# A change to a kernel

A Trainium2 kernel in Tile. Each change is traced through the code before it is run; then its result is given, and at the end why.

## The inputs

From the reference program:

~~~python
D_MODEL = 1024
BATCH = 1
SEQ = 128
DEPTH = 2
DEC_BATCH = 1
DEC_SEQ = 512
PAST_LEN = 128
GRID_W = 64
D_MIX = 1024
Q_BLK = 128
ROPE_BASE = 10000.0
NORM_EPS = 1e-6
NEG_INF = -1e30
F32 = jnp.float32
W_A = 256
H_A = 4
N_A = 64
LORA_W = 64
LORA_A = 64
GN_EPS = 64e-5
W_B = 256
H_B = 4
KV_B = 2
G_B = 2
HD_B = 64
WINDOW = 128
W_C = 256
NB_C = 4
BS_C = 64
CONV_W = 4
C_RG = 8.0
W_D = 256
H_D = 4
DQ_D = 32
HD_D = 64
PROJ_SIZES = (W_A, W_A, W_A, LORA_W, LORA_A, W_A,
              H_B * HD_B, KV_B * HD_B, KV_B * HD_B, W_B,
              W_C, W_C,
              H_D * 2 * DQ_D, H_D * 2 * DQ_D, H_D * HD_D, W_D)
P_TOTAL = 3456
kernel_name = 'hybrid_diffusion_prefix_step'
~~~

The reference program's inputs, by name, type and shape:

~~~text
x_prompt: float32 [1, 128, 1024]
x_sample: float32 [1, 512, 1024]
c: float32 [1, 1024]
cache_win_k: float32 [1, 2, 128, 2, 64]
cache_win_v: float32 [1, 2, 128, 2, 64]
cache_diff_k: float32 [1, 2, 128, 4, 2, 32]
cache_diff_v: float32 [1, 2, 128, 4, 64]
state_rwkv: float32 [1, 2, 2, 4, 64, 64]
state_lru: float32 [1, 2, 2, 256]
c_ctx: float32 [1024]
w_mod: float32 [2, 1024, 3072]
b_mod: float32 [2, 3072]
g_pre: float32 [2, 1024]
g_post: float32 [2, 1024]
w_in: float32 [2, 1024, 3456]
w_out: float32 [2, 1024, 1024]
rwkv_w0: float32 [2, 2, 256]
rwkv_w_up: float32 [2, 2, 64, 256]
rwkv_a0: float32 [2, 2, 256]
rwkv_a_up: float32 [2, 2, 64, 256]
rwkv_k_k: float32 [2, 256]
rwkv_k_a: float32 [2, 256]
rwkv_r_k: float32 [2, 4, 64]
rwkv_gn_g: float32 [2, 256]
rwkv_gn_b: float32 [2, 256]
win_sink: float32 [2, 4]
lru_conv_w: float32 [2, 4, 256]
lru_conv_b: float32 [2, 256]
lru_wa: float32 [2, 2, 4, 64, 64]
lru_ba: float32 [2, 2, 256]
lru_wx: float32 [2, 2, 4, 64, 64]
lru_bx: float32 [2, 2, 256]
lru_lambda: float32 [2, 2, 256]
diff_lambda: float32 [2, 4, 32]
diff_subln_g: float32 [2, 64]
~~~

## The kernel

This version passes the check below. Parts that the changes do not touch are left out, as marked.

~~~python
import itertools
import math
from contextlib import ExitStack, contextmanager
import numpy as np
import concourse.bass as bass
import concourse.tile as tile
from concourse import mybir
F32 = mybir.dt.float32
F32R = mybir.dt.float32r
I32 = mybir.dt.int32
AF = mybir.ActivationFunctionType
ALU = mybir.AluOpType
AX = mybir.AxisListType
PSUM = bass.MemoryType.PSUM
L = 2
D = 1024
T = 640
NT = 5
KC = 8
NCH = 10
EPS = 1e-6
C_ID = 0
C_AT = 128
C_WM = C_AT + 256
C_IND = C_WM + 256
C_SEL = C_IND + 2
C_C64 = C_SEL + 2
C_S64 = C_C64 + 256
C_C32 = C_S64 + 256
C_S32 = C_C32 + 128
C_EYE = C_S32 + 128
NCONST = C_EYE + 64
_o = 0
PCOL = {}
for _n, _w in [("gpre", 8), ("gpost", 8), ("bmod", 24), ("kk", 2), ("ka", 2), ("w0", 4), ("a0", 4), ("rk", 2),
               ("cw", 8), ("cb", 2), ("ba", 4), ("bx", 4), ("lam", 4), ("h0", 4), ("sub", 1),
               ("dl", 128), ("sink", 4)]:
    PCOL[_n] = _o
    _o += _w
NPAR = _o
DECAY = math.exp(-0.5)
U = 1280
SLOTS = {"HA": 4, "HB": 4, "WP": 3.2, "WQ": 3.2, "ZA": 4, "K": 4, "KPP": 0.2, "F": 14.2}
N_RAW = 2
RAW = 1024
f = lambda *us: tuple(("F", u) for u in us)
M_H = (("HA", 0), ("HB", 0))
M_WC = ((("WP", 0), ("WP", 1.6)), (("WQ", 0), ("WQ", 1.6)))
M_WF = ((("WP", 0), ("WP", 0.8)), (("WP", 1.6), ("WP", 2.4)))
M_SV, M_T1 = ("F", 0), f(13.2, 13.4, 13.6)
M_KF, M_RF, M_KK, M_WA = ("K", 0), ("K", 1), ("K", 2), ("K", 3)
M_TMO = 8
M_DQ = f(10, 11, 9)
M_ST = f(*(10 + 0.2 * k for k in range(10)))
M_LORA, M_SEG = ("F", 13.8), ("K", 3.5)
M_PT = (("ZA", 0), ("ZA", 0.5), ("ZA", 1), ("ZA", 1.5), ("ZA", 2), ("ZA", 2.5))
M_KR = (f(2, 3), f(4, 5))
M_AT = ("ZA", 0)
M_BKT = (f(4, 5), (("K", 0), ("K", 1)))
M_BK = (f(10, 11), f(6, 7))
M_KT = (("F", 6), ("K", 2))
M_X, M_IT, M_Z = (("F", 7), ("WQ", 2)), ((("KPP", 0), ("F", 7.8)), (("KPP", 0), ("WQ", 2.8))), (("F", 7), ("WQ", 2))
M_N = M_NT = f(12, 6)
M_NS, M_Y = (("WQ", 0), ("WQ", 2)), ("WQ", 1)
M_S, M_FIN = (("K", 2), ("K", 0)), ("K", 0.8)
M_SQ, M_GN, M_BON = ("WQ", 2), ("K", 2.4), ("WQ", 0)
M_MIX = (("K", 3), None, ("F", 12), ("F", 7))
M_EW = f(10, 10.4, 10.8, 11.2)
M_PK, M_CK, M_CKH, M_KPP = ("F", 13.2), ("WQ", 3), ("F", 13.95), ("KPP", 0)
M_QP, M_KP = (("ZA", 0), ("ZA", 2)), (("ZA", 1), ("ZA", 3))
M_E = (("K", 1), ("K", 1.5), ("F", 6), ("F", 6.5))
M_DSQ = ("F", 13.2)
M_CX, M_CV, M_LT, M_LH, M_LW = ("F", 2), ("F", 3.02), f(4.04, 4.54, 5.04) + (("K", 0),), ("K", 0.5), ("K", 2)
M_MS = ((("WQ", 0), ("WQ", 1)), (("HA", 0), ("HA", 1)), (("HA", 2), ("HA", 3)), (("HB", 0), ("HB", 1)))
M_WA_ = [("WP", 0), ("WP", 0.8), ("WP", 1.6), ("WP", 2.4), ("HB", 2), ("HB", 2.8)]
M_WB = [("ZA", 0), ("ZA", 0.8), ("ZA", 1.6), ("ZA", 2.4)]
M_YO = f(2, 2.8, 3.6, 4.4, 5.2)
M_GP = f(10, 11)
M_PX, M_HF = f(12, 12.8), f(8, 8.4, 9, 9.4)
M_X0, M_XN0, M_HF0, M_S80 = f(8, 8.8, 9.6, 10.4, 11.2), f(0, 0.8, 1.6, 2.4, 3.2), f(13, 13.4), f(12.8, 13.8)
M_MW0 = [("ZA", 0.8 * k) for k in range(5)] + [("K", 0.8 * k) for k in range(5)] + [("F", 4 + 0.8 * k) for k in range(5)]
del f
HP = 2000
E_BANKS = (6, 1), (2,), (7,)
CUT = 22
GATE = {0: (1, 0), 1: (1, 1), 2: (3, 0), 3: (3, 1), 6: (2, 0), 7: (2, 1), 13: (0, 0), 14: (0, 1)}
def _consts():
    c = np.zeros((128, NCONST), np.float32)
    c[:, C_ID:C_ID + 128] = np.eye(128, dtype=np.float32)
    s = (np.arange(128) % 64)[:, None]
    t = np.arange(64)[None]
    c[:, C_AT:C_AT + 256] = np.concatenate([s < t, s <= t, s > t, s >= t], 1)
    p = np.arange(128)
    c[:, C_WM:C_WM + 128] = np.where(p[None] >= p[:, None], 0.0, -1e30)
    c[:, C_WM + 128:C_WM + 256] = np.where(p[None] <= p[:, None], 0.0, -1e30)
    c[:, C_EYE:C_EYE + 64] = np.concatenate([np.eye(64), np.eye(64)], 0)
    c[:, C_IND] = p < 64
    c[:, C_IND + 1] = p >= 64
    for r in range(2):
        c[r::32, C_SEL + r] = 1.0
    tok = np.arange(512)
    pos = [(tok // 64).astype(np.float32), (tok % 64).astype(np.float32)]
    for dim, co, so in ((64, C_C64, C_S64), (32, C_C32, C_S32)):
        q = dim // 4
        inv = (np.float32(10000.0) ** (-np.arange(0, dim // 2, 2, dtype=np.float32) / np.float32(dim // 2))).astype(np.float32)
        cs, sn = [], []
        for ps in pos:
            ang = ps[:, None] * inv[None]
            cs += [np.cos(ang), np.cos(ang)]
            sn += [-np.sin(ang), np.sin(ang)]
        cs = np.concatenate(cs, 1).astype(np.float32)
        sn = np.concatenate(sn, 1).astype(np.float32)
        for i in range(4):
            c[:, co + i * dim:co + (i + 1) * dim] = cs[i * 128:(i + 1) * 128]
            c[:, so + i * dim:so + (i + 1) * dim] = sn[i * 128:(i + 1) * 128]
    return c
def _perm_gk(n0):
    i = np.arange(256).reshape(2, 2, 64)
    return n0 + i.transpose(1, 0, 2).reshape(-1)
TMC = 6
FMT = 15
def _col_order():
    r = np.arange
    ar, ak, av, wa, ag, bq, bk, bg, cx, cg, dq, dk, dv, dg = (
        0, 256, 512, 768, 896, 1152, 1408, 1664, 1920, 2176, 2432, 2688, 2944, 3200)
    tm = np.concatenate([r(bk, bk + 256), _perm_gk(bq), r(dk, dk + 256), r(dv, dv + 256), r(dq, dq + 256), r(av, av + 256)])
    fm = np.concatenate([_perm_gk(bg), r(dg, dg + 256), r(cx, cx + 256), r(cg, cg + 256),
                         r(ak, ak + 256), r(wa, wa + 128), r(ar, ar + 256), r(ag, ag + 256)])
    return tm, fm
def prepare(inp):
    f = lambda n: np.asarray(inp[n], np.float32)
    o = {}
    o["consts"] = _consts()
    o["x0"] = np.concatenate([f("x_sample")[0], f("x_prompt")[0]], 0)
    cc = np.stack([f("c")[0], f("c_ctx")], -1)
    o["cvec"] = np.ascontiguousarray(cc.reshape(KC, 128, 2).transpose(1, 0, 2))
    tm, fm = _col_order()
    w = f("w_in")
    def chunks(w, n):
        a = w.reshape(L, KC, 128, -1, n)
        return np.ascontiguousarray(a.transpose(0, 3, 2, 1, 4))
    o["w_tm"] = chunks(w[:, :, tm], 256)
    o["w_fm"] = chunks(w[:, :, fm], 128)
    rows = np.concatenate([np.arange(256), _perm_gk(256), np.arange(512, 1024)])
    o["w_o"] = chunks(f("w_out")[:, rows], 256)
    k = np.arange(D).reshape(KC, 1, 128)
    cols = np.concatenate([np.concatenate([k, D + k], 1).reshape(-1), 2 * D + np.arange(D)])
    o["w_m"] = chunks(f("w_mod")[:, :, cols], 256)
    par = np.zeros((L, 128, NPAR), np.float32)
    def put(n, a):
        par[:, :, PCOL[n]:PCOL[n] + a.shape[2]] = a
    fmv = lambda a: a.reshape(L, -1, 128).transpose(0, 2, 1)
    put("gpre", fmv(f("g_pre")))
    put("bmod", fmv(f("b_mod")))
    put("gpost", fmv(f("g_post")))
    put("kk", fmv(f("rwkv_k_k")))
    put("ka", fmv(f("rwkv_k_a")))
    put("w0", fmv(f("rwkv_w0").reshape(L, 512)))
    put("a0", fmv(f("rwkv_a0").reshape(L, 512)))
    put("rk", fmv(f("rwkv_r_k").reshape(L, 256)))
    put("cw", fmv(f("lru_conv_w").reshape(L, 1024)))
    put("cb", fmv(f("lru_conv_b")))
    put("ba", fmv(f("lru_ba").reshape(L, 512)))
    put("bx", fmv(f("lru_bx").reshape(L, 512)))
    put("lam", fmv(f("lru_lambda").reshape(L, 512)))
    put("h0", fmv(f("state_lru")[0].reshape(L, 512)))
    put("sub", np.tile(f("diff_subln_g"), (1, 2))[:, :, None])
    put("dl", np.broadcast_to(f("diff_lambda").reshape(L, 1, 128), (L, 128, 128)))
    sk = f("win_sink").reshape(L, 2, 2).transpose(0, 2, 1).reshape(L, 1, 4)
    put("sink", np.broadcast_to(sk, (L, 128, 4)))
    o["par"] = par
    o["rows"] = np.concatenate([f("rwkv_gn_g"), f("rwkv_gn_b")], 1)
    o["lora"] = np.ascontiguousarray(np.concatenate([f("rwkv_w_up"), f("rwkv_a_up")], 2).transpose(0, 2, 1, 3))
    lw = np.stack([f("lru_wa"), f("lru_wx")], 2)
    lw = lw.reshape(L, 2, 2, 2, 2, 64, 64).transpose(0, 4, 5, 1, 2, 3, 6)
    o["lruw"] = np.ascontiguousarray(lw.reshape(L, 128, 8, 64))
    st = f("state_rwkv")[0].reshape(L, 2, 2, 2, 64, 64)
    o["s0"] = np.ascontiguousarray(st.transpose(0, 3, 5, 1, 2, 4).reshape(L, 128, 4, 64))
    o["cwk"] = np.ascontiguousarray(f("cache_win_k")[0].reshape(L, 128, 128).transpose(0, 2, 1))
    o["cwv"] = np.ascontiguousarray(f("cache_win_v")[0].reshape(L, 128, 128))
    dk = f("cache_diff_k")[0].reshape(L, 128, 8, 32).transpose(0, 3, 2, 1)
    o["cdk"] = np.ascontiguousarray(np.concatenate([dk, dk, dk], 1))
    o["cdv"] = np.ascontiguousarray(f("cache_diff_v")[0].reshape(L, 128, 256))
    return o
OUTS = {"y": (T, D), "nwk": (L, 128, 128), "nwv": (L, 128, 128), "ndk": (L, 128, 256), "ndv": (L, 128, 256),
        "nsr": (L, 128, 4, 64), "nsl": (L, 128, 4)}
def finish(r):
    y = r["y"]
    sr = r["nsr"].reshape(L, 2, 64, 2, 2, 64).transpose(0, 3, 4, 1, 5, 2).reshape(1, L, 2, 4, 64, 64)
    sl = r["nsl"].reshape(L, 128, 2, 2).transpose(0, 2, 3, 1).reshape(1, L, 2, 256)
    c = np.ascontiguousarray
    return (c(y[512:])[None], c(y[:512])[None],
            r["nwk"].reshape(1, L, 128, 2, 64), r["nwv"].reshape(1, L, 128, 2, 64),
            r["ndk"].reshape(1, L, 128, 4, 2, 32), r["ndv"].reshape(1, L, 128, 4, 64), c(sr), c(sl))
class Net:
    def __init__(self, tc, es, I, O, dbg=None):
        self.tc, self.nc, self.I, self.O = tc, tc.nc, I, O
        self.dbg = dbg or {}
        nc = tc.nc
        self.V, self.A, self.G, self.P = nc.vector, nc.scalar, nc.gpsimd, nc.tensor
        self.pool = es.enter_context(tc.tile_pool(name="sb", bufs=1))
        self.ps = es.enter_context(tc.tile_pool(name="ps", bufs=1, space=PSUM))
        self.dram = es.enter_context(tc.tile_pool(name="dr", bufs=1, space=bass.MemoryType.DRAM))
        self.slots = {}
        self.banks = self.ps.tile([128, 8, 512], F32, name="banks")
        self.n = 0
        self.rot = {}
        self.sm_tag = "sm"
        self.t_banks = (4, 5)
    def sb(self, shape, tag, bufs=1, dt=F32):
        self.n += 1
        return self.pool.tile(list(shape), dt, tag=tag, bufs=bufs, name=f"{tag}_{self.n}")
    def new(self, *slots, dt=F32):
        for k in slots:
            self.n += 1
            self.slots[k] = dt, self.pool.tile([128, round(SLOTS[k] * U)], dt, tag=k, bufs=1, name=f"{k}_{self.n}")
    def at(self, place, shape, dt=F32):
        has, tile = self.slots[place[0]]
        o, n = round(place[1] * U), math.prod(shape[1:])
        assert o + n <= round(SLOTS[place[0]] * U), (place, shape)
        v = tile[0:shape[0], o:o + n]
        if dt != has:
            v = v.bitcast(dt)
        if len(shape) > 2:
            ax = "abcdef"[:len(shape) - 1]
            v = v.rearrange(f"p ({' '.join(ax)}) -> p {' '.join(ax)}", **dict(zip(ax, shape[1:])))
        return v
    def turn(self, key, places):
        k = self.rot.get(key, 0)
        self.rot[key] = k + 1
        return places[k % len(places)]
    def sm(self, shape, dt=F32):
        return self.sb(shape, self.sm_tag, 16 if self.sm_tag == "sm" else 12, dt)
    def psv(self, v, shape):
        v = v[0:shape[0], 0:math.prod(shape[1:])]
        if len(shape) > 2:
            ax = "abcdef"[:len(shape) - 1]
            v = v.rearrange(f"p ({' '.join(ax)}) -> p {' '.join(ax)}", **dict(zip(ax, shape[1:])))
        return v
    def bank(self, b, shape):
        return self.psv(self.banks[:, b, :], shape)
    def pair(self, b, shape=None):
        v = self.banks[:, b:b + 2, :]
        return v if shape is None else self.psv(v.rearrange("p a b -> p (a b)"), shape)
    def pg(self, shape):
        return self.bank(self.turn("g", (0, 1)), shape)
    def pt(self, shape):
        return self.bank(self.turn("t", self.t_banks), shape)
    def pr(self, shape):
        return self.bank(self.turn("r", self.r_banks), shape)
    def prp(self):
        return self.pair(self.turn("rp", self.r_pairs))
    def pp(self):
        return self.pair(self.turn("p", (4, 6)))
    def mm(self, out, lhsT, rhs, start=True, stop=True):
        self.P.matmul(out, lhsT, rhs, start=start, stop=stop)
    def dump(self, name, ap):
        if name in self.dbg:
            self.nc.sync.dma_start(self.dbg[name], ap)
    def rsqrt(self, out, x, scale, eps):
        V = self.V
        n = x.shape[-1]
        v, w, y = (self.sm([128, n]) for _ in range(3))
        V.tensor_scalar(v, x, scale, eps, op0=ALU.mult, op1=ALU.add)
        V.tensor_scalar(y.bitcast(I32), v.bitcast(I32), -0.5, float(0x5F3759DF), op0=ALU.mult, op1=ALU.add)
        V.tensor_scalar(w, v, -0.5, None, op0=ALU.mult)
        for it in range(3):
            q = self.sm([128, n])
            if n == 1:
                V.scalar_tensor_tensor(q, y, y, w, op0=ALU.mult, op1=ALU.mult)
            else:
                V.tensor_tensor(q, y, y, op=ALU.mult)
                V.tensor_tensor(q, q, w, op=ALU.mult)
# ... lines 274 to 277 left out
    def setup(self):
        nc, I = self.nc, self.I
        cv = self.sb([128, KC, 2], "cv")
        nc.sync.dma_start(cv, I["cvec"])
        self.c = self.sb([128, NCONST], "const")
        nc.sync.dma_start(self.c, I["consts"])
        self.ident = self.c[:, C_ID:C_ID + 128]
        self.cs = self.sb([128, KC, 32], "cs")
        self.G.memset(self.cs, 0.0)
        th = self.sb([128, KC, 2], "th")
        self.A.activation(th, cv, AF.Tanh, scale=0.5)
        h = self.sb([128, KC, 2], "th2")
        self.V.scalar_tensor_tensor(h, th, 1.0, cv, op0=ALU.add, op1=ALU.mult)
        self.V.tensor_scalar(self.cs[:, :, 0:2], h, 0.5, None, op0=ALU.mult)
        self.xd = self.dram.tile([T, D], F32, name="xd")
    def params(self, l):
        nc, I = self.nc, self.I
        p = self.sb([128, NPAR], "par", 2)
        nc.sync.dma_start(p, I["par"][l])
        return lambda n, j=0, w=1: p[:, PCOL[n] + j:PCOL[n] + j + w]
    def layer_weights(self, l):
        nc, I = self.nc, self.I
        self.lora = self.at(M_LORA, [128, 2, 256])
        nc.sync.dma_start(self.lora, I["lora"][l])
# ... lines 302 to 314 left out
    def mod_columns(self, s):
        ps = self.pg([128, 2, 2])
        for j in range(2):
            self.mm(ps[:, j, :], s[:, 128 * j:128 * j + 128], self.c[:, C_SEL:C_SEL + 2])
        return ps
    def modulation(self, l, par, start=False):
        V = self.V
        gmul, gadd = self.mod[l]
        for k in range(KC):
            self.mark("modulation")
            ps = self.mod_columns(self.mod_chunk(l, k, start))
            V.tensor_scalar(gadd[:, k, :], ps[:, 0, :], par("bmod", k), None, op0=ALU.add)
            t = self.sb([128, 2], "smm", 2)
            V.tensor_scalar(t, ps[:, 1, :], par("bmod", 8 + k), 1.0, op0=ALU.add, op1=ALU.add)
            V.tensor_scalar(gmul[:, k, :], t, par("gpre", k), None, op0=ALU.mult)
            yield
    def gates(self, l, par):
        gg = self.gg
        for i in range(4):
            self.mark("modulation")
            ps = self.mod_columns(self.mod_chunk(l, KC + i, False))
            for j in range(2):
                k = 2 * i + j
                self.V.tensor_scalar(gg[:, k, :], ps[:, j, :], par("bmod", 16 + k), par("gpost", k), op0=ALU.add, op1=ALU.mult)
            yield
    def mod_tiles(self, l):
        self.mod[l] = self.sb([128, KC, 2], "gmul", 2), self.sb([128, KC, 2], "gadd", 2)
    def gate_rows(self):
        self.gp = [self.at(u, [128, 1024]) for u in M_GP]
        for st in range(2):
            for q in range(2):
                ps = self.pg([128, 512])
                for k in range(4):
                    self.mm(ps[:, 128 * k:128 * k + 128], self.gg[:, 4 * q + k, st:st + 1].to_broadcast([128, 128]), self.ident)
                self.A.activation(self.gp[st][:, 512 * q:512 * q + 512], ps, AF.Copy)
    def norm(self, x, xn):
        ss = self.sm([128, 1])
        self.A.activation(xn, x, AF.Square, accum_out=ss)
        r = self.sm([128, 1])
        self.rsqrt(r, ss, 1.0 / D, EPS)
        self.V.tensor_scalar(xn, x, r, None, op0=ALU.mult)
    def modulate(self, i, xn, mod, places):
# ... lines 357 to 359 left out
        for q in range(2):
# ... lines 361 to 364 left out
            for k in range(4):
                kk = 4 * q + k
                self.A.activation(h[:, k, :], ps[:, k, :], AF.Identity,
                                  bias=gadd[:, kk, st:st + 1], scale=gmul[:, kk, st:st + 1])
            self.split(self.hhi[:, 4 * q:4 * q + 4, tk], self.hlo[:, 4 * q:4 * q + 4, tk], h)
    def split(self, hi, lo, x, eng=None):
        if eng == "act":
            self.A.activation(hi, x, AF.Copy)
        else:
            self.G.tensor_scalar(hi, x, 1.0, 0.0, op0=ALU.mult, op1=ALU.add)
        self.V.tensor_tensor(lo, x, hi.bitcast(F32), op=ALU.subtract)
    def raw(self):
        self.n += 1
        return self.pool.tile([128, RAW], F32, tag="raw", bufs=N_RAW, name=f"raw_{self.n}")
    def weight(self, pieces, hi, lo):
        for src, sel in pieces:
            k, n = src.shape[1:]
            w = self.raw()[:, 0:k * n].rearrange("p (k n) -> p k n", n=n)
            self.nc.sync.dma_start(w, src)
            self.split(sel(hi), sel(lo), w, "act")
        return hi, lo
    def w256(self, src):
        places = self.turn("wc", M_WC)
        if self.slots["WQ"][0] != F32R:
            places = M_WC[0]
        if isinstance(src, list):
            n = 128 * len(src)
            pieces = [(a, lambda t, j=j: t[:, :, 128 * j:128 * j + 128]) for j, a in enumerate(src)]
        else:
            n = 256
            pieces = [(src[:, 4 * j:4 * j + 4, :], lambda t, j=j: t[:, 4 * j:4 * j + 4, :]) for j in range(2)]
        return self.weight(pieces, *(self.at(u, [128, KC, n], F32R) for u in places))
    def w128(self, src):
        return self.weight([(src, lambda t: t)], *(self.at(u, [128, KC, 128], F32R) for u in self.turn("wf", M_WF)))
    def gemm_tm(self, ps, ahi, alo, w):
        hi, lo = w
        n = len(ahi)
        for k in range(n):
            self.mm(ps, ahi[k], hi[k], start=k == 0, stop=False)
            self.mm(ps, ahi[k], lo[k], start=False, stop=False)
            self.mm(ps, alo[k], hi[k], start=False, stop=k == n - 1)
    def gemm_fm(self, ps, w, j, half):
        hi, lo = w
        s = slice(320 * half, 320 * half + 320)
        c = slice(128 * j, 128 * j + 128)
        for k in range(KC):
            self.mm(ps, hi[:, k, c], self.hhi[:, k, s], start=k == 0, stop=False)
            self.mm(ps, hi[:, k, c], self.hlo[:, k, s], start=False, stop=False)
            self.mm(ps, lo[:, k, c], self.hhi[:, k, s], start=False, stop=k == KC - 1)
    def t1(self, shape):
        return self.at(self.turn("t1", M_T1), shape)
    def rope(self, E, dst, x, i, nh, dim, co, so):
        c = self.c
        cs = c[:, co + i * dim:co + (i + 1) * dim].unsqueeze(1).to_broadcast([128, nh, dim])
        sn = c[:, so + i * dim:so + (i + 1) * dim].rearrange("p (g t s) -> p g t s", g=2, t=2)
        t1 = dst.rearrange("p (h d) -> p h d", d=dim)
        t2 = self.t1([128, 2, nh, 2, dim // 4])
        E.tensor_tensor(t1, x.rearrange("p (h d) -> p h d", d=dim), cs, op=ALU.mult)
        xs = x.rearrange("p (h g t s) -> p t h g s", g=2, t=2, s=dim // 4)
        ds = dst.rearrange("p (h g t s) -> p t h g s", g=2, t=2, s=dim // 4)
        for t in range(2):
            E.tensor_tensor(t2[:, t], xs[:, 1 - t], sn[:, :, t, :].unsqueeze(1).to_broadcast([128, nh, 2, dim // 4]), op=ALU.mult)
            E.tensor_tensor(ds[:, t], ds[:, t], t2[:, t], op=ALU.add)
    def tm_alloc(self, l):
        I, nc = self.I, self.nc
# ... lines 430 to 434 left out
        self.qkv = self.dram.tile([3, 128, NT, 256], F32, tag="qkv", bufs=2, name=f"qkv_{self.n}")
        self.SV = self.at(M_SV, [128, NT, 2, 4, 64])
        ctx = self.sb([128, 2, 128], "ctx")
# ... lines 438 to 440 left out
    def tm_chunk(self, l, ch):
        w = [[t[:, k, :] for k in range(KC)] for t in self.w256(self.I["w_tm"][l, ch])]
        later = None
        for i in (4, 0, 1, 2, 3):
            self.mark("tm_chunk")
            tk = slice(i * 128, i * 128 + 128)
            ps = self.pg([128, 256])
            self.gemm_tm(ps, [self.hhi[:, k, tk] for k in range(KC)], [self.hlo[:, k, tk] for k in range(KC)], w)
            if later:
                later()
# ... lines 451 to 465 left out
            def rest():
                pt = self.pt([128, 128])
                self.P.transpose(pt, r, self.ident)
                A.activation(self.kT[:, i * 128:i * 128 + 128], pt, AF.Copy)
# ... lines 470 to 476 left out
            def rest():
                pt = self.pt([128, 2, 128])
                for g in range(2):
                    self.P.transpose(pt[:, g, :], r[:, 128 * g:128 * g + 128], self.ident)
                A.activation(self.qT[:, :, tk], pt, AF.Copy)
# ... lines 482 to 503 left out
    def fm(self, l, ts, w):
        for j, t in enumerate(ts):
            for half in range(2):
                ps = self.pg([128, 320])
                self.gemm_fm(ps, w, j, half)
                self.fm_evac(l, t, half, ps)
    def fm_evac(self, l, t, half, ps):
        A, V = self.A, self.V
# ... lines 512 to 526 left out
        elif t in (4, 5):
            if t == 4 and half == 0:
                self.cx = self.at(M_CX, [128, 2, 646])
                self.G.memset(self.cx, 0.0)
            m = t - 4
# ... lines 532 to 549 left out
    def window_probs(self, i, g):
        V, A = self.V, self.A
# ... lines 552 to 581 left out
    def window_values(self, i, g, n, lo, hi, e, s, es):
        V, A, P = self.V, self.A, self.P
# ... lines 584 to 618 left out
    def diff_lam(self, l, lam_init):
        V, A = self.V, self.A
        pr = self.at(M_CKH, [128, 2, 32])
        dl = self.par("dl", 0, 128).rearrange("p (a b c) -> p a b c", a=2, b=2)
        V.tensor_tensor(pr, dl[:, :, 0, :], dl[:, :, 1, :], op=ALU.mult)
        sm = self.sm([128, 2])
        V.reduce_sum(sm, pr, axis=AX.X)
        A.activation(sm, sm, AF.Exp)
        d = self.sm([128, 1])
        V.tensor_tensor(d, sm[:, 0:1], sm[:, 1:2], op=ALU.subtract)
        self.nlam = self.sb([128, 1], "nlam")
        V.tensor_scalar(self.nlam, d, -1.0, -lam_init, op0=ALU.mult, op1=ALU.add)
    def diff_pack(self, l, h):
        A, V, G, P = self.A, self.V, self.G, self.P
# ... lines 633 to 656 left out
        raw = self.at(M_CK, [96, 2, 128])
# ... lines 658 to 663 left out
    def diff_probs(self, h, i, qp, kp, kpp):
        V, A = self.V, self.A
# ... lines 666 to 669 left out
        sums = self.sm([128, 2])
        e = [self.at(self.turn("e", M_E), [128, 2, 320]) for m in range(2)]
        for m in range(2):
            ps = self.pair(4 + 2 * m)
# ... lines 674 to 680 left out
    def diff_values(self, h, i, e, sums):
        V, A, P = self.V, self.A, self.P
# ... lines 683 to 704 left out
    def diff(self, l, lam_init):
        V, G, P = self.V, self.G, self.P
        self.mark("diff")
        self.diff_lam(l, lam_init)
        self.dqt, self.dkt, self.dv = (self.at(u, [128, NT, 256]) for u in M_DQ)
        for j, t in enumerate((self.dqt, self.dkt, self.dv)):
            self.nc.sync.dma_start(t, self.qkv[j])
        self.dr0 = self.sb([128, 2, 2 * NT], "dr0")
        self.dvc = self.sb([128, 256], "ctx")
        self.nc.sync.dma_start(self.dvc, self.I["cdv"][l])
        self.dy = self.dqt
        last = None
        packs = self.diff_pack(l, 0)
        for h in range(4):
            for i in (4, 0, 1, 2, 3):
                self.mark("diff")
                u = self.diff_probs(h, i, *packs)
                if last:
                    self.diff_values(*last)
                last = u
                if h == 2 and i == 0:
                    self.diff_out(0, lam_init)
                if i == 2 and h < 3:
                    nxt = self.diff_pack(l, h + 1)
                yield
            packs = nxt
        self.mark("diff")
        self.diff_values(*last)
        self.diff_out(1, lam_init)
    def diff_out(self, m, lam_init):
        V, G, P = self.V, self.G, self.P
# ... lines 736 to 753 left out
    def lru(self, l):
        V, A, G = self.V, self.A, self.G
        self.mark("lru")
        cx = self.cx
        lruw = self.at(M_LW, [128, 8, 64])
        self.nc.sync.dma_start(lruw, self.I["lruw"][l])
        y = self.at(M_CV, [128, 2, 646])
        for m in range(2):
            V.tensor_scalar(y[:, m, 2:645], cx[:, m, 2:645], self.par("cw", 4 + m), self.par("cb", m),
# ... lines 763 to 782 left out
        sp4 = self.sb([128, 4], "sp4")
        V.tensor_scalar(sp4, sp2, 4.0, None, op0=ALU.mult)
        hb = self.sb([128, 8], "hb")
# ... lines 786 to 788 left out
        for m in range(2):
            h0 = self.at(M_LH, [128, T])
            for d in range(2):
                j = 2 * d + m
                t0_, t1_, a, q = (self.at(u, [128, T]) for u in M_LT)
                th = [t0_, t1_]
                for gate in range(2):
# ... lines 796 to 831 left out
    def rwkv_norm(self):
        V, A, G, P = self.V, self.A, self.G, self.P
# ... lines 834 to 867 left out
    def rwkv_pre(self, d):
        V, A, G = self.V, self.A, self.G
# ... lines 870 to 880 left out
        for m in range(2):
# ... lines 882 to 902 left out
            KR = self.KR[d, m] = self.at(M_KR[d][m], [128, NCH, 2, 64])
# ... lines 904 to 910 left out
            BK = self.bk[d, m] = self.at(M_BK[d][m], [128, NT, 4, 64])
# ... lines 912 to 920 left out
    def rwkv_mats(self, d):
        V = self.V
        AT = self.AT[d] = self.at(M_AT, [128, 2, NT, 4, 128])
# ... lines 924 to 935 left out
    def rwkv_ends(self, d):
        A, G, P = self.A, self.G, self.P
# ... lines 938 to 948 left out
    def rwkv_keys(self, d):
        A, P, AT, SV = self.A, self.P, self.AT[d], self.SV
        KT = self.KT = self.at(M_KT[d], [128, NT, 4, 64])
# ... lines 952 to 970 left out
    def rwkv_inv(self, d):
        V, A, G, nc = self.V, self.A, self.G, self.nc
        AT = self.AT[d]
        self.n += 1
        xd, nd, ntd = (self.dram.tile([80, 32, 32], F32, tag=f"inv{k}", bufs=2, name=f"inv{k}_{self.n}") for k in range(3))
# ... lines 976 to 980 left out
        X, N = self.at(M_X[d], [80, 32, 32]), self.at(M_N[d], [80, 32, 32])
# ... lines 982 to 984 left out
        for j in (range(31, 0, -1) if d == 0 else range(31)):
# ... lines 986 to 989 left out
            for cs, e in parts:
                n = cs.stop - cs.start
                if n > 0:
                    E = (G, V)[e]
# ... lines 994 to 1000 left out
        NT_ = self.at(M_NT[d], [128, 20, 32])
# ... lines 1002 to 1028 left out
    def step(self, d, c):
        return c if d == 0 else (7 - c if c < 8 else 17 - c)
    def rwkv_solve(self, d):
        V, A, G, P = self.V, self.A, self.G, self.P
        AT, KT, SV = self.AT[d], self.KT, self.SV
        NS = self.NS[d] = self.at(M_NS[d], [128, NCH, 2, 64])
# ... lines 1035 to 1038 left out
        for i0 in range(0, NT, 2):
# ... lines 1040 to 1062 left out
            for m in range(2):
                KR = self.KR[d, m][:, 2 * i0:2 * i0 + 2 * n].rearrange("q (i p) a t -> q p i a t", p=2)
# ... lines 1065 to 1086 left out
    def rwkv_chain(self, l):
        V, A, G, nc = self.V, self.A, self.G, self.nc
        S = self.S = [self.at(u, [128, 8, 2, 64]) for u in M_S]
        s0 = self.I["s0"][l].rearrange("p (d m) i -> p d m i", d=2)
        fin = self.at(M_FIN, [128, 2, 2, 64])
        for d in range(2):
            nc.sync.dma_start(S[d][:, 0], s0[:, d])
# ... lines 1094 to 1111 left out
            V.tensor_tensor(fin[:, d], ps[:, d], self.NS[d][:, 9 - d], op=ALU.add)
        nc.sync.dma_start(self.O["nsr"][l], fin.rearrange("p d m i -> p (d m) i"))
    def rwkv_read(self, l):
        V = self.V
        for i0, n in ((0, 4), (4, 1)):
            ps = self.prp().rearrange("q a (i m t) -> q a i m t", i=4, m=2)
            for i in range(i0, i0 + n):
                for hp in range(2):
                    for m in range(2):
                        rw = slice(64 * hp, 64 * hp + 64)
                        for p in range(2):
                            c = 2 * i + p
                            o = ps[64 * p:64 * p + 64, hp, i - i0, m, :]
                            if i < 4:
                                self.mm(o, self.KR[0, m][rw, c, 1, :], self.S[0][rw, self.step(0, c), m, :], start=True, stop=False)
                                self.mm(o, self.KR[1, m][rw, c, 1, :], self.S[1][rw, self.step(1, c), m, :], start=False, stop=True)
                            else:
                                d = 1 - p
                                self.mm(o, self.KR[d, m][rw, c, 1, :], self.NS[d][rw, 8 + d, m, :])
            yt = self.Y[:, i0:i0 + n, :].rearrange("p i (m h e) -> p i m h e", m=2, h=2)
            for hp in range(2):
                V.tensor_tensor(yt[:, :, :, hp, :], yt[:, :, :, hp, :], ps[:, hp, 0:n], op=ALU.add)
    def rwkv_out(self, l):
        V, A, G, P, nc = self.V, self.A, self.G, self.P, self.nc
        gn = self.at(M_GN, [128, 512])
        nc.sync.dma_start(gn, self.I["rows"][l, 0:512].partition_broadcast(128))
        gb = lambda o: gn[:, o:o + 256].unsqueeze(1).to_broadcast([128, NT, 256])
        bon = self.at(M_BON, [128, NT, 4, 64])
        for p in range(2):
            rw = slice(64 * p, 64 * p + 64)
            G.tensor_tensor(bon[rw], self.SV[rw, :, p], self.bon[rw].rearrange("p (i h) -> p i h", h=4).unsqueeze(3)
                            .to_broadcast([64, NT, 4, 64]), op=ALU.mult)
        bon = bon.rearrange("p i h e -> p i (h e)")
        G.tensor_tensor(bon, bon, gb(256), op=ALU.add)
        y = self.Y
        yv = y.rearrange("p i (h d) -> p (i h) d", d=64)
        bc = lambda z: z.unsqueeze(2).to_broadcast([128, 20, 64])
        mu = self.sm([128, 20])
        V.reduce_sum(mu, yv, axis=AX.X)
        V.tensor_scalar(mu, mu, 1.0 / 64, None, op0=ALU.mult)
        V.tensor_tensor(yv, yv, bc(mu), op=ALU.subtract)
        sq = self.at(M_SQ, [128, 20, 64])
        A.activation(sq, yv, AF.Square)
        ss = self.sm([128, 20])
        V.reduce_sum(ss, sq, axis=AX.X)
        rs = self.sm([128, 20])
        self.rsqrt(rs, ss, 1.0 / 64, 64e-5)
        V.tensor_tensor(yv, yv, bc(rs), op=ALU.mult)
        V.tensor_tensor(y, y, gb(0), op=ALU.mult)
        V.tensor_tensor(y, y, bon, op=ALU.add)
        for i in range(NT):
            pt = self.pr([128, 2, 128])
            for m in range(2):
                P.transpose(pt[:, m, :], y[:, i, 128 * m:128 * m + 128], self.ident)
            mx = self.mix[0][:, :, i * 128:(i + 1) * 128]
            V.scalar_tensor_tensor(mx, pt, 0.5, mx, op0=ALU.mult, op1=ALU.mult)
    def split_mix(self, b):
        hi, lo = (self.at(u, [128, 2, T], F32R) for u in M_MS[b])
        self.split(hi, lo, self.mix[b])
        return [hi[:, 0], hi[:, 1]], [lo[:, 0], lo[:, 1]]
    def w_out(self, l, n, b, place):
        hi, lo = (self.at((place[0], place[1] + u), [128, 2, 256], F32R) for u in (0, 0.4))
        return self.weight([(self.I["w_o"][l, n][:, 2 * b:2 * b + 2, :], lambda t: t)], hi, lo)
    def out_rest(self, l):
        mh, ml = [], []
        for b in (1, 2, 3):
            h, o = self.split_mix(b)
            mh, ml = mh + h, ml + o
        self.yo = [self.at(u, [128, 1024]) for u in M_YO]
        for n in range(4):
            w = [self.w_out(l, n, b, self.turn("wa", M_WA_)) for b in (1, 2, 3)]
            w = [[t[:, j] for q in w for t in (q[part],) for j in range(2)] for part in range(2)]
            for i in (4, 0, 1, 2, 3):
                tk = slice(i * 128, i * 128 + 128)
                ps = self.pg([128, 256])
                self.gemm_tm(ps, [a[:, tk] for a in mh], [a[:, tk] for a in ml], w)
                self.A.activation(self.yo[i][:, 256 * n:256 * n + 256], ps, AF.Copy)
    def out_rwkv(self, l, mod):
        w = [self.w_out(l, n, 0, M_WB[n]) for n in range(4)]
        w = [[[t[:, j] for j in range(2)] for t in q] for q in w]
        mh, ml = self.split_mix(0)
        for i in (4, 0, 1, 2, 3):
            tk = slice(i * 128, i * 128 + 128)
            ps = self.pair(self.turn("o", (0, 2)), [128, 4, 256])
            for n in range(4):
                self.gemm_tm(ps[:, n, :], [a[:, tk] for a in mh], [a[:, tk] for a in ml], w[n])
            y = self.yo[i]
            self.V.tensor_tensor(y, y, ps.rearrange("p a b -> p (a b)"), op=ALU.add)
            self.post(l, i, y, mod)
    def post(self, l, i, y, mod):
        V, A, nc = self.V, self.A, self.nc
        x = self.at(self.turn("px", M_PX), [128, 1024])
        nc.sync.dma_start(x, (self.I["x0"] if l == 0 else self.xd)[i * 128:(i + 1) * 128, :])
        ss = self.sm([128, 1])
        A.activation(self.pair(4, [128, 1024]), y, AF.Square, accum_out=ss)
        r = self.sm([128, 1])
        self.rsqrt(r, ss, 1.0 / D, EPS)
        V.scalar_tensor_tensor(y, y, r, self.gp[0 if i < 4 else 1], op0=ALU.mult, op1=ALU.mult)
        self.G.tensor_tensor(x, x, y, op=ALU.add)
        nc.sync.dma_start((self.xd if l + 1 < L else self.O["y"])[i * 128:(i + 1) * 128, :], x)
        if l + 1 < L:
            self.norm(x, y)
            self.modulate(i, y, mod, M_HF)
    def mark(self, label):
        pass
    def run(self):
        self._l = 0
        self.mark("setup")
        self.setup()
        par = self.params(0)
        self.new("F", "ZA", "K")
        xn = []
        for i in (4, 0, 1, 2, 3):
            x = self.at(M_X0[i], [128, 1024])
            self.nc.sync.dma_start(x, self.I["x0"][i * 128:(i + 1) * 128, :])
            xn.append((i, self.at(M_XN0[i], [128, 1024])))
            self.mark("prenorm")
            self.norm(x, xn[-1][1])
        self.mark("modulation")
        self.t_banks = (4, 5, 6, 7)
        self.mod = {}
        self.mod_tiles(0)
        for _ in self.modulation(0, par, True):
            pass
        self.mark("prenorm")
        self.new("HA", "HB", "WP", "WQ", dt=F32R)
        self.hhi, self.hlo = (self.at(u, [128, KC, T], F32R) for u in M_H)
        for i, z in xn:
            self.modulate(i, z, self.mod[0], M_HF0)
        for l in range(L):
            par = self.layer(l, par)
    def layer(self, l, par):
        lam_init = 0.8 - 0.6 * math.exp(-0.3 * l)
        I = self.I
        self._l = l
        self.par = par
        self.mix = {}
        self.rot = {}
        self.t_banks = (4, 5)
        self.r_banks, self.r_pairs = (2, 3, 6, 7), (2, 6)
        if l:
            self.new("ZA")
        self.new("KPP")
        self.layer_weights(l)
        self.tm_alloc(l)
        self.gg = self.sb([128, KC, 2], "gg")
        mods = [self.gates(l, par)]
        nxt = None
        if l + 1 < L:
            nxt = self.params(l + 1)
            self.mod_tiles(l + 1)
            mods.append(self.modulation(l + 1, nxt))
        mods = itertools.chain(*mods)
        self.mark("fm1")
        for ts in ((8, 9), (10, 11), (12,)):
            self.fm(l, ts, self.w256([I["w_fm"][l, t] for t in ts]))
        self.tm_chunk(l, 5)
        with self.first():
            self.mark("rwkv_norm")
            self.rwkv_norm()
            for name in ("pre", "mats", "ends", "inv", "keys"):
                self.stage(name, 0)
        self.sm_tag = "sm"
        for ch in (1, 0, 3, 4, 2):
            self.tm_chunk(l, ch)
            next(mods, None)
            next(mods, None)
        self.new("WQ")
        with self.first():
            self.stage("solve", 0)
        self.r_banks, self.r_pairs, self.t_banks = E_BANKS
        with self.first():
            for name in ("pre", "mats", "ends", "inv", "keys", "solve"):
                self.stage(name, 1)
        self.sm_tag = "smw"
        win = self.window(l)
        for t in (13, 14, 2, 3, 6, 7):
            for _ in range(2):
                next(win, None)
            self.mark("fm2")
            self.fm(l, (t,), self.w128(I["w_fm"][l, t]))
        for _ in win:
            pass
        for t in (0, 1):
            self.mark("fm2")
            self.fm(l, (t,), self.w128(I["w_fm"][l, t]))
        self.r_banks, self.r_pairs = (2, 3), (2,)
        with self.first():
            self.mark("rwkv_chain")
            self.rwkv_chain(l)
            self.mark("rwkv_read")
            self.rwkv_read(l)
            self.mark("rwkv_out")
            self.rwkv_out(l)
        for t in (4, 5):
            self.mark("fm2")
            self.fm(l, (t,), self.w128(I["w_fm"][l, t]))
        self.t_banks = (0, 1)
        self.sm_tag = "sm"
        self.new("ZA", "KPP", dt=F32R)
        lru = self.lru(l)
        for n, _ in enumerate(self.diff(l, lam_init)):
            if n % 4 == 3:
                next(lru, None)
        for _ in itertools.chain(lru, mods):
            pass
        self.t_banks = (4, 5, 6, 7)
        self.mark("out_rest")
        self.out_rest(l)
        self.mark("gate_rows")
        self.gate_rows()
        self.mark("out_rwkv")
        self.new("WQ", dt=F32R)
        self.t_banks = (6, 7)
        self.out_rwkv(l, self.mod.get(l + 1))
        return nxt
    @contextmanager
    def first(self):
        tag, self.sm_tag = self.sm_tag, "smr"
        with self.tc.high_priority(offset=HP):
            yield
        self.sm_tag = tag
    def stage(self, name, d):
        self.mark(f"rwkv_{name}{d}_")
        getattr(self, "rwkv_" + name)(d)
def body(tc, I, O, dbg=None):
    with ExitStack() as es:
        Net(tc, es, I, O, dbg).run()
def context(nc):
    return tile.TileContext(nc, schedule_with_timeline_sim=True)
def kernel(**inputs):
    import concourse.bacc as bacc
    from concourse.bass_utils import run_bass_kernel_spmd
    nc = bacc.Bacc("TRN2", target_bir_lowering=False, num_devices=1)
    arrays = prepare(inputs)
    I = {n: nc.dram_tensor(f"in_{n}", a.shape, F32, kind="ExternalInput").ap() for n, a in arrays.items()}
    O = {n: nc.dram_tensor(f"out_{n}", s, F32, kind="ExternalOutput").ap() for n, s in OUTS.items()}
    with context(nc) as tc:
        body(tc, I, O)
    r = run_bass_kernel_spmd(nc, [{f"in_{n}": a for n, a in arrays.items()}], core_ids=[0])
    return finish({n: r.results[0][f"out_{n}"] for n in OUTS})
~~~

## The check

Each version is built for the chip and then run in the instruction-level simulator with its race detector on. The run must end, and the outputs must be finite and agree with the reference within bounds. A version can fail by a data race, a semaphore race, a deadlock, NaN or inf, wrong values, a read of memory that it has not written, or a refusal by the build. The simulator fills memory that was never written with NaN and refuses most reads of bytes that still belong to an earlier tile. Tile gives a tile its slot at its first write; tiles of one tag take their slots in the order in which the code first writes them, while other ready work may be reordered; a deadlock over slots is found when the kernel is built. The race detector takes semaphore waits and drains, with what follows from them, as order. Queue order serves between TensorE's matmuls and transposes, except in the row-tile case below; on another engine it does not order a compute instruction's write after an earlier compute instruction's read, whatever the distance. It also counts as data races, when nothing orders them, two engines on one PSUM bank and 32-partition quadrant, reads included; two matmuls from different row tiles of one tiling mode into one bank and quadrant; and two Pool instructions in which different Q7 cores both read or both write the same 16 partitions, the cores being counted from each operand's start partition. A wait on an engine's compute instruction covers its earlier compute instructions. Most reads of SBUF or PSUM bytes last written under another tensor's name are refused, padding included.

## Change 1, to the kernel above

~~~diff
--- before.py
+++ after.py
@@ -62,15 +62,15 @@
 M_X, M_IT, M_Z = (("F", 7), ("WQ", 2)), ((("KPP", 0), ("F", 7.8)), (("KPP", 0), ("WQ", 2.8))), (("F", 7), ("WQ", 2))
 M_N = M_NT = f(12, 6)
 M_NS, M_Y = (("WQ", 0), ("WQ", 2)), ("WQ", 1)
-M_S, M_FIN = (("K", 2), ("K", 0)), ("K", 0.8)
-M_SQ, M_GN, M_BON = ("WQ", 2), ("K", 2.4), ("WQ", 0)
+M_S, M_FIN = (("K", 2.1), ("K", 0)), ("K", 0.8)
+M_SQ, M_GN, M_BON = ("WQ", 2), ("K", 2.5), ("WQ", 0)
 M_MIX = (("K", 3), None, ("F", 12), ("F", 7))
 M_EW = f(10, 10.4, 10.8, 11.2)
 M_PK, M_CK, M_CKH, M_KPP = ("F", 13.2), ("WQ", 3), ("F", 13.95), ("KPP", 0)
 M_QP, M_KP = (("ZA", 0), ("ZA", 2)), (("ZA", 1), ("ZA", 3))
-M_E = (("K", 1), ("K", 1.5), ("F", 6), ("F", 6.5))
+M_E = tuple(("HA", 0.5 * k) for k in range(8))
 M_DSQ = ("F", 13.2)
-M_CX, M_CV, M_LT, M_LH, M_LW = ("F", 2), ("F", 3.02), f(4.04, 4.54, 5.04) + (("K", 0),), ("K", 0.5), ("K", 2)
+M_CX, M_CV, M_LT, M_LH, M_LW = ("K", 1), ("HB", 0), tuple(("HB", 1.02 + 0.5 * k) for k in range(4)), ("HB", 3.1), ("K", 2.1)
 M_MS = ((("WQ", 0), ("WQ", 1)), (("HA", 0), ("HA", 1)), (("HA", 2), ("HA", 3)), (("HB", 0), ("HB", 1)))
 M_WA_ = [("WP", 0), ("WP", 0.8), ("WP", 1.6), ("WP", 2.4), ("HB", 2), ("HB", 2.8)]
 M_WB = [("ZA", 0), ("ZA", 0.8), ("ZA", 1.6), ("ZA", 2.4)]
@@ -1309,12 +1309,14 @@
         self.t_banks = (0, 1)
         self.sm_tag = "sm"
         self.new("ZA", "KPP", dt=F32R)
+        self.new("HA", "HB")
         lru = self.lru(l)
         for n, _ in enumerate(self.diff(l, lam_init)):
             if n % 4 == 3:
                 next(lru, None)
         for _ in itertools.chain(lru, mods):
             pass
+        self.new("HA", "HB", dt=F32R)
         self.t_banks = (4, 5, 6, 7)
         self.mark("out_rest")
         self.out_rest(l)
~~~

### Trace

1. The diff, in order.
 - `M_S[0]` moves from K 2 to K 2.1, and `M_GN` from K 2.4 to K 2.5.
 - `M_E` becomes eight places in HA, 0.5 apart.
 - `M_CX` moves from F 2 to K 1, `M_CV`, `M_LT` and `M_LH` move into HB, and `M_LW` moves to K 2.1.
 - In `layer`, `self.new("HA", "HB")` (F32) is added before `lru`/`diff`, and `self.new("HA", "HB", dt=F32R)` before `out_rest`. Both use tags HA and HB with `bufs=1`. No PSUM bank changes.

2. K layout, in floats (U = 1280). S[1] takes 0..1024 and fin 1024..1280. CX starts at 1280 with 2*646 = 1292, so it ends at 2572. S[0] starts at 2688 with 1024 and ends at 3712. gn starts at 3200 and ends at 3712. lruw starts at 2688 and ends at 3200. mix[0] starts at 3840. Does CX touch a live S or mix[0]? It ends 116 floats below S[0] and far below mix[0], so no.

3. gn overlaps S[0] from 3200 to 3712. Its DMA is written in `rwkv_out`, after `rwkv_read` has read S. Both are views of one K tile, so tracked accesses supply the wait. KT[1] at K 2..3 is read by `rwkv_solve(1)`, traced before the chain. The body of the chain is partly left out, but S[0] stays inside the KT[1] range.

4. HA layout: `[128, 2, 320]` is 640 floats. Place 7 starts at 4480 and ends at 5120, exactly the slot of 4*1280, so the assertion in `at` holds. The rotation hands out two per `diff_probs`, so a place returns after four calls, against two before.

5. HB layout: CV is 0..1292. LT starts at 1306, 1946, 2586 and 3226, and the last ends at 3866. LH is 3968..4608. Nothing overlaps and all fit in 5120. The dtype is F32, as these views had in F and K. Neither tag grows, so there is no space question.

6. Who holds the old HA and HB tiles? `run` does `self.new("HA", "HB", "WP", "WQ", dt=F32R)` and then `self.hhi, self.hlo = (self.at(u, [128, KC, T], F32R) for u in M_H)`. KC*T = 5120, so hhi is all of tile HA#1 and hlo all of HB#1. `new` replaces only the entry in `self.slots`, so the attributes still name HA#1 and HB#1. No printed line binds them again.

7. Layer 0 by hand. `fm` for t = 4, 5 reads HA#1 and HB#1. The added line makes HA#2 and HB#2. `diff_probs` takes its `e` places from HA#2, and `lru` takes `y` from HB#2. The next added line makes HA#3 and HB#3, where `split_mix(1)`, `split_mix(2)` and `split_mix(3)` write. Then `out_rwkv` calls `post`, which with `l + 1 < L` (1 < 2) calls `self.modulate(i, y, mod, M_HF)`. That ends in `self.split(self.hhi[:, 4 * q:4 * q + 4, tk], self.hlo[...], h)`, a write into HA#1 and HB#1. Layer 1's `tm_chunk` and `gemm_fm` read them again.

8. Can HA#2 get its slot? The tag has one slot. HA#2 takes it at its first write, in layer 0's `diff`, once HA#1 is released. The release of HA#1 depends on all its accessors, including `split` in layer 0's `post` and the matmuls of layer 1.

9. Does that `split` depend on HA#2? For i = 4 it needs h, from y, from `self.yo[4]`, whose `out_rest` matmuls read split mixes 1 to 3. Mix 1 has no fixed place and its window body is left out. Split mix 1 is itself written in HA#3, and HA#3 needs the release of HA#2, hence HA#2's accesses in `diff`. So HA#2 waits for HA#1, HA#1 waits for `post`, `post` waits for HA#3, and HA#3 waits for HA#2. The cycle closes.

10. HB gives the same ring: HB#2 in `lru`, HB#3 in `split_mix(3)`, then `post` writing hlo in HB#1. In the old code `split_mix` and hhi shared one tile, so no slot had to change hands.

11. Could an omitted line bind hhi again? `modulate` has three lines out before its loop and `tm_alloc` five. Nothing printed indicates it, and the diff touches none of them. With `self.hhi` bound once in `run`, the cycle stands.

12. Weighing: the layouts close. The slot cycle does not depend on the schedule and arises while slots are given out, before any simulated access could read stale bytes. The forecast is a deadlock over the HA and HB slots, found when the kernel is built.

Verdict before the run: it deadlocks (chance of passing: 4 in 100).

### Result

The version deadlocked.

~~~text
DeadlockException: Deadlock detected!
Tile hb_659_10444 (needed by I-10445, InstTensorScalarPtr from kernel.py::786) is waiting for a slot of tag 'hb' of pool 'sb' (bufs=1); all of that tag's slots are held by hb_264_4642.
Tile sp4_658_10442 (needed by I-10443, InstTensorScalarPtr from kernel.py::784) is waiting for a slot of tag 'sp4' of pool 'sb' (bufs=1); all of that tag's slots are held by sp4_263_4640.
Tile WQ_390_5889 (needed by I-5906, InstTensorScalarPtr from kernel.py::374) is waiting for a slot of tag 'WQ' of pool 'sb' (bufs=1); all of that tag's slots are held by WQ_150_2309.
Tile ctx_498_6362 (needed by I-6363, InstDMACopy from kernel.py::439) is waiting for a slot of tag 'ctx' of pool 'sb' (bufs=1); all of that tag's slots are held by ctx_238_4427.
Tile raw_372_5413 (needed by I-5414, InstDMACopy from kernel.py::309) is waiting for a slot of tag 'raw' of pool 'sb' (bufs=2); all of that tag's slots are held by raw_368_5393, raw_369_5399.
Tile HB_233_4414 (needed by I-4600, InstTensorScalarPtr from kernel.py::762) is waiting for a slot of tag 'HB' of pool 'sb' (bufs=1); all of that tag's slots are held by HB_71_330.
Tile HA_232_4413 (needed by I-4470, InstActivation from kernel.py::679) is waiting for a slot of tag 'HA' of pool 'sb' (bufs=1); all of that tag's slots are held by HA_70_329.
If the tiles on a line above must be live at the same time, raise bufs= for their tag or give some of them another tag.
  line 1351, in kernel: with context(nc) as tc:
~~~

## Trying a fix

Steps 6 to 10 found it: `HA_232_4413` waits for `HA_70_329`, and `HB_233_4414` for `HB_71_330`, the tiles `self.hhi` and `self.hlo` still name. Both must be bound to the third HA and HB tiles before `post` writes layer 1's activations.

~~~diff
--- before.py
+++ after.py
@@ -1318,4 +1318,5 @@
             pass
         self.new("HA", "HB", dt=F32R)
+        self.hhi, self.hlo = (self.at(u, [128, KC, T], F32R) for u in M_H)
         self.t_banks = (4, 5, 6, 7)
         self.mark("out_rest")
~~~

The first HA and HB tiles now end with layer 0's `fm` for t = 5, the second with `diff` and `lru`, so each slot passes forward. `post` overwrites the split mixes inside one tile, which is tracked as before the change. No slot grows. The remaining risk is a left-out line of `lru` or `diff` that reads padding its new tile never wrote; the printed convolution range 2:645 makes that unlikely but not excluded. Chance of passing: 83 in 100.

The patched version passed the check.

The run confirms that binding the two names again ends the slot cycle and that the moved layouts pass the check; the patched version was not run on a chip. The patch cures the fault for the check and keeps the whole change. `post` again overwrites the tiles of the split mixes, the same reuse as before the change. The forecast's padding risk was a guess at left-out lines, and the pass shows no such fault.

## Why change 1 failed

Tags `HA` and `HB` have one slot each (`bufs=1`), and a tile gives up its slot only after all its accessors. The code sets the count; the release rule is Tile's slot allocation. The first write to the tile that a later `new` makes therefore waits for every access, through any view, to the tile that holds the slot.

Before the change, `new` was called once for these tags, in `run`. `split_mix` and `post` wrote the same tile, so ordinary waits on overlapping bytes ordered them and no slot changed hands.

On a chip. The build stops while the instructions are being ordered, so no program exists and nothing reaches a chip.

The trace in hindsight. The forecast was right, and by the real cause. Step 6 decided it by noting that `new` replaces only the slot entry; steps 7 to 9 closed the ring, and step 10 found its twin in `HB`. Recounted: the last place of `M_E` ends at 5120, `M_LT` runs from 1306 to 3866, CX ends at 2572 and S[0] starts at 2688. Step 11 rested on left-out lines of `modulate` and `tm_alloc`. It counts five for `tm_alloc`, where eight are out (430 to 434 and 438 to 440), and passes over the four in the loop of `modulate` (361 to 364); the forecast does not change by this. The slot holders in the message, and the pass of the patched version, which adds only the rebinding, support the reading of step 11 that no left-out line moves `hhi` off the first tile before layer 0's `post`. That pass also supports the layouts of steps 2 to 5 in the simulator.

To carry over. When a change gives a fresh tile in mid-kernel to a tag whose slots are all held, list every attribute that still holds a view of an old tile. Check whether a later access through such a view, a read as well as a write, depends on the new tile.
